# A change to a kernel

A Trainium2 kernel in raw Bass. Each change is traced through the code before it is run; then its result is given, and at the end why.

## The inputs

From the reference program:

~~~python
D_MODEL = 2048
BATCH = 1
SEQ = 256
DEPTH = 1
N_MIXERS = 3
HEAD_DIM = 64
N_HEADS = D_MODEL // HEAD_DIM
BRANCH = N_HEADS * HEAD_DIM
N_KV_A = N_HEADS // 8
KV_A = N_KV_A * HEAD_DIM
WINDOW = 128
BLOCK = 128
NORM_EPS = 1e-6
NEG = -1e30
A_COLS = BRANCH + 2 * KV_A + BRANCH
B_COLS = 4 * BRANCH
C_COLS = 4 * BRANCH + N_HEADS
HEAD_DIM_2 = 128
MOBA_HEADS = 8
MOBA_BLOCK = 256
MOBA_TOPK = 3
DSA_HEADS = 8
IDX_HEADS = 16
IDX_DIM = 64
DSA_TOPK_MAX = 256
D_FF = 4 * D_MODEL
ROPE_THETA = 10000.0
Q_CHUNK = 32
RMS_EPS = 1e-6
MOBA_W = MOBA_HEADS * HEAD_DIM_2
DSA_W = DSA_HEADS * HEAD_DIM_2
IN_SIZES = (3 * MOBA_W, 3 * DSA_W, IDX_HEADS * IDX_DIM, IDX_DIM, IDX_HEADS, D_MODEL, D_MODEL)
D_IN = 3 * MOBA_W + 3 * DSA_W + IDX_HEADS * IDX_DIM + IDX_DIM + IDX_HEADS + 2 * D_MODEL
_drawn_inputs = setup_inputs
def setup_inputs(seed=0):
    out = dict(first_inputs(seed))
    for name, value in second_inputs(seed + 1).items():
        if name != "x":
            out[name + "_2"] = value
    return out
def setup_inputs(seed=0):
    import zlib
    import numpy as np
    out = dict(_drawn_inputs(seed))
    spreads = {}
    factors = {'g_post': 2.715,
     'g_pre_mix_2': 2.948,
     'g_post_mix_2': 65.128,
     'g_pre_ffn_2': 69.134,
     'g_post_ffn_2': 120.921}
    for name, (base, spread) in spreads.items():
        noise = np.random.default_rng([zlib.crc32(name.encode()), seed]).standard_normal(out[name].shape)
        drawn = base * np.exp(spread * noise) if base else spread * noise
        out[name] = __import__('jax').numpy.asarray(drawn.astype(out[name].dtype))
    for name, factor in factors.items():
        out[name] = (out[name] * factor).astype(out[name].dtype)
    return out
~~~

## The kernel

This version passes the check below. Parts that the changes do not touch are left out, as marked.

~~~python
from contextlib import ExitStack
import numpy as np
import concourse.bass as bass
from concourse import mybir
F32 = mybir.dt.float32
F32R = mybir.dt.float32r
ALU = mybir.AluOpType
ACT = mybir.ActivationFunctionType
AX = mybir.AxisListType
P = 128
D = 2048
SEQ = 256
T = SEQ // P
KT = D // P
CH = 512
KG = 2
QUAD = 32
QUADS = P // QUAD
MOVES = 16 * QUADS * QUADS
UNIT = KG * CH
SLOTS = 4
UPT = KT // KG
# ... lines 23 to 26 left out
HEADS_A = 32
DH_A = 64
KV_A = 4
GROUP_A = HEADS_A // KV_A
KV_COLS = KV_A * DH_A
WINDOW = 128
MASK_W = P + SEQ
# ... lines 34 to 45 left out
SCALE_A = DH_A ** -0.5
# ... lines 47 to 49 left out
FAR = 1e34
LOWEST = -3.4e38
PICKED = -3.0e38
PICKED_BELOW = -2.0e38
TURN_KV, TURN_Q, TURN_ZQ, TURN_Z_LAST, TURN_OUT = 0, 1, 2, 8, 9
TURN_QI, TURN_KI, TURN_QI_2, TURN_GRP, TURN_GATE, TURN_YAB, TURN_YAB_LAST = 13, 14, 15, 16, 28, 30, 39
# ... lines 56 to 64 stand in the diff
WARM_FIRST = 11
X_AFTER, X_AFTER_Q = {6: 0, 7: 1}, {0: 2, 1: 3}
SQUARES_AT = {5: ((0, 0), (1, 0)), 6: ((0, 1), (1, 1)), 7: ((0, 2),)}
SQUARES_AT_Q = {0: ((1, 2),), 1: ((0, 3), (1, 3))}
INDEX_AT = {2: (0, 1), 3: (2, 3), 4: (4, 5, 6, 7), 5: (8, 9), 6: (10, 11, 12, 13), 7: (14, 15)}
C_ID = 0
C_ONE = C_ID + P
C_DIST = C_ONE + P
C_CAUSAL = C_DIST + MASK_W
C_SLOPE = C_CAUSAL + MASK_W
# ... lines 75 to 82 left out
def shape_constants():
# ... lines 84 to 90 left out
    out[:, C_DIST:C_DIST + MASK_W] = np.where(seen, -dist / SCALE_A, -FAR)
    out[:, C_CAUSAL:C_CAUSAL + MASK_W] = np.where(dist >= 0, 0.0, MASKED)
# ... lines 93 to 102 left out
def two_block_kernel(nc, x_in, x_t_in, w_in_a, w_out_a, w_ada, w_in_2, w_moba, w_dsa, w_o, w_ff1, w_ff2,
                     b_ada, g_post, g_post_mix, g_post_ffn, sinks, vecs_in, consts_in, out):
    ctx = ExitStack()
    with ctx:
        def sb(name, shape, dt=F32, on=ctx):
            return on.enter_context(nc.sbuf_tensor(name, shape, dt))
        def sem(name):
            return ctx.enter_context(nc.semaphore(name))
# ... lines 111 to 118 left out
        acc_a = sb("acc_a", [P, D])
        acc_b = sb("acc_b", [P, D])
# ... lines 121 to 137 left out
        with ExitStack() as a:
            o_gated_t = sb("o_gated_t", [P, KT, SEQ], on=a)
            o_t = sb("o_t", [P, GROUP_A // 2, SEQ], on=a)
# ... lines 141 to 143 left out
            v1_cur = sb("v1_cur", [P, T, DH_A], on=a)
            q1_tok = sb("q1_tok", [P, T, CH], on=a)
            q1_t = sb("q1_t", [P, GROUP_A // 2, SEQ], on=a)
            bias1 = sb("bias1", [P, 2, MASK_W], on=a)
            s1 = sb("s1", [P, 2, MASK_W], on=a)
            p1_t = sb("p1_t", [P, 2, MASK_W], on=a)
            z_silu = sb("z_silu", [P, T, CH], on=a)
            slope_cur = sb("slope_cur", [P, GROUP_A], on=a)
            sink_cur = sb("sink_cur", [P, GROUP_A], on=a)
            sink = sb("sink", [P, HEADS_A], on=a)
            sink_sc = sb("sink_sc", [P, HEADS_A], on=a)
            sink_raw_cur = sb("sink_raw_cur", [P, GROUP_A], on=a)
            m1 = sb("m1", [P, 2, T], on=a)
            sink_e = sb("sink_e", [P, GROUP_A, T], on=a)
            neg_cur = sb("neg_cur", [P, GROUP_A, T], on=a)
            l_cur = sb("l_cur", [P, GROUP_A, T], on=a)
# ... lines 160 to 164 left out
        with ExitStack() as a:
# ... lines 166 to 168 left out
            with ExitStack() as a2:
# ... lines 170 to 177 left out
                masks = sb("masks", [P, 2, MASK_W], on=a2)
# ... lines 179 to 193 left out
        f_tok = acc_b[:, 0:T * CH].rearrange("p (t n) -> p t n", t=T)
# ... lines 195 to 199 left out
        p_blk = post_gain[:, 0:4 * MASK_W]
# ... lines 201 to 203 left out
        f_blk = acc_b[:, T * CH:2 * T * CH]
# ... lines 205 to 207 left out
        ident = consts[:, C_ID:C_ID + P]
        dist8 = consts[:, C_DIST:C_DIST + MASK_W]
        causal = consts[:, C_CAUSAL:C_CAUSAL + MASK_W]
        ones = consts[:, C_ONE:C_ONE + P]
        banks = [ctx.enter_context(nc.psum_tensor(f"bank{n}", [P, CH], F32)) for n in range(8)]
        PAIR_A, PAIR_B = 0, 1
        pair = [banks[0:2], banks[2:4]]
        SCORES, TURNED, OUTS = 4, 6, 7
        def index_bank(h):
            return pair[PAIR_A][h % 2] if h // 2 % 2 == 0 else banks[SCORES + h % 2]
# ... lines 218 to 270 left out
        kv_cur_ready = sem("kv_cur_ready")
        heads_cur = sem("heads_cur")
        sink_scaled = sem("sink_scaled")
        bias_ready = sem("bias_ready")
        s1_ready = sem("s1_ready")
        s1_seen = sem("s1_seen")
# ... lines 277 to 282 stand in the diff
        o1_kept = sem("o1_kept")
        sink_exp = sem("sink_exp")
        l1_step = sem("l1_step")
        z_sig = sem("z_sig")
        o_gated = sem("o_gated")
        og_turned = sem("og_turned")
# ... lines 289 to 340 left out
        ADA_OUT_UNITS = [(n, s) for n, slots in enumerate(ADA_OUT) for s in slots]
        ADA_WO_UNITS = [(n, s) for n, slots in enumerate(ADA_WO) for s in slots]
# ... lines 343 to 349 left out
        def gate_quarter(q):
            return acc_a[:, q * CH:(q + 1) * CH]
# ... lines 352 to 362 left out
        def two(ap, k=2):
            return ap.rearrange("p (k n) -> p k n", k=k)
# ... lines 365 to 386 left out
        def move_p(eng, j, i):
            eng.dma_start(p_back[j * QUAD:(j + 1) * QUAD, i * MASK_W:(i + 1) * MASK_W],
                          p_blk[i * QUAD:(i + 1) * QUAD, j * MASK_W:(j + 1) * MASK_W]).then_inc(p2_moved, 16)
        @block.sync
        def _(sp):
            def load(turn, s, src, first=False):
                if not first:
                    sp.wait_ge(lo_ready, unit_of(turn, s) - SLOTS + 1)
                dst = two(raw[:, s % SLOTS, :], src.shape[1])[:, :, 0:src.shape[2]]
                sp.dma_start(dst, src).then_inc(raw_loaded[s % SLOTS], 16)
# ... lines 397 to 460 left out
            def read_y(c):
                blocks = y_home[bass.ds(c, 1), :, :].rearrange("o (i f) (j n) -> (o j) f i n", i=QUADS, j=QUADS)
                dst = y_t[:, bass.ds(c * (CH // P), CH // P), :].rearrange("p b n -> p (b n)")
                dst = dst.rearrange("p (i n) -> p i n", i=QUADS)
                sp.wait_ge(y_written, c * 16 + 16)
                for j in range(QUADS):
                    sp.dma_start(dst[j * QUAD:(j + 1) * QUAD], blocks[j]).then_inc(y_loaded, 16)
# ... lines 468 to 483 left out
            def read_f(c):
                blocks = f_home[bass.ds(c, 1), :, :].rearrange("o (i f) (j n) -> (o j) f i n", i=QUADS, j=QUADS)
                dst = f_t[:, bass.ds(c * (T * CH), T * CH)].rearrange("p (i n) -> p i n", i=QUADS)
# ... lines 487 to 489 left out
                for j in range(QUADS):
                    sp.dma_start(dst[j * QUAD:(j + 1) * QUAD], blocks[j]).then_inc(f_loaded, 16)
# ... lines 492 to 520 left out
        def _(pool):
# ... lines 522 to 556 left out
            pool.memset(s1[:, 0, 0:P], 0.0).then_inc(zeros_ready, 1)
# ... lines 558 to 640 left out
        def _(act):
            def split(turn, s, first=False):
# ... lines 643 to 646 left out
                act.activation(used(w_hi, turn, s), used(raw, turn, s), ACT.Copy).then_inc(hi_ready, 1)
            def norm_squares(r, t, junk):
                for c in range(CHUNKS):
                    act.wait_ge(x_new, ((r - 1) * T + t) * CHUNKS + c + 1)
                    act.activation(junk[:, t, c * CH:(c + 1) * CH], x[:, t, c * CH:(c + 1) * CH], ACT.Square,
                                   accum_out=x_sq_part[:, t, c:c + 1]).then_inc(x_squared, 1)
            def first_squares(t, c):
                act.wait_ge(x_loaded[c], 16)
                act.activation(y1[:, t, c * CH:(c + 1) * CH], x[:, t, c * CH:(c + 1) * CH], ACT.Square,
                               accum_out=x_sq_part[:, t, c:c + 1]).then_inc(x_squared, 1)
# ... lines 657 to 662 left out
            def back_root(r):
                act.wait_ge(x_stat, X_STATS[r] + 5)
                act.wait_ge(x_squared, T * CHUNKS * (r + 1))
                act.activation(x_rstd[:, 1:2], x_sq_part[:, 1, CHUNKS - 1:CHUNKS], ACT.Sqrt, bias=x_sq[:, 1:2],
                               scale=1.0 / D).then_inc(x_root, 1)
            def norm_row(r):
                act.wait_ge(rstd_spread, r)
                act.activation(rstd_row[:, :], pair[PAIR_B][0][:, 0:SEQ], ACT.Copy).then_inc(rstd_row_ready, 1)
            def norm_hi(r, s):
# ... lines 672 to 675 left out
                for kk in range(KG):
                    k = KG * s + kk
                    act.wait_ge(n_scaled, KT * (r - 1) + k + 1)
                    act.activation(h_hi[:, k, :], norm_tmp[:, s % 2, kk * SEQ:(kk + 1) * SEQ], ACT.Identity,
                                   bias=pre_shift[:, k:k + 1]).then_inc(n_rounded, 1)
# ... lines 681 to 688 left out
            def first_hi_of(k):
                act.activation(h_hi[:, k, :], x_t[:, k, :], ACT.Copy, scale=vecs[:, V_PRE + k:V_PRE + k + 1])\
# ... lines 691 to 695 left out
            def first_turn(turn):
                for s in range(FIRST_BY_K):
                    for kk in range(KG):
# ... lines 699 to 705 left out
                        act.activation(w_hi[:, s, w], raw[:, s, w], ACT.Copy).then_inc(hi_ready if kk else first_hi, 1)
# ... lines 707 to 712 left out
            def load_exp():
                act.activation(root_one[:, :], root_one[:, :], ACT.Exp)
            def load_sqrt():
                act.activation(root_one[:, :], root_one[:, :], ACT.Sqrt)
            def round_sum(n, part, units):
# ... lines 718 to 720 left out
                act.activation(sum_hi[:, n % 2, :], part, ACT.Copy).then_inc(sum_hi_ready, 1)
            def round_gate(n, q):
                round_sum(SUMS_GATE[n] + q, gate_quarter(q), GATE_UNITS[n])
            def y_roots(r, t, squares):
                act.wait_ge(y_stat, 2 * ((r - 1) * T + t) + 2)
                act.wait_ge(y_squared, squares)
                act.activation(y_rstd[:, t:t + 1], y_sq[:, t, CHUNKS - 1:CHUNKS], ACT.Sqrt, bias=y_var[:, t:t + 1],
                               scale=1.0 / D).then_inc(y_root, 1)
# ... lines 729 to 742 left out
            def round_h(src, s):
                act.activation(h_hi[:, KG * s:KG * s + KG, :], src[:, KG * s:KG * s + KG, :], ACT.Copy)\
                    .then_inc(h_hi_ready, 1)
            def round_y(s):
                act.activation(y_tokens_of(h_hi, s), y_blocks_of(s), ACT.Copy).then_inc(h_hi_ready, 1)
# ... lines 748 to 752 left out
            def square_y(p, t, turn, chunk, n, col, scratch):
                chunk_result(t, turn, chunk)
                act.wait_ge(y_squared, n)
                act.activation(scratch[:, :], pair[p][t][:, :], ACT.Square, accum_out=y_sq[:, t, col:col + 1])\
                    .then_inc(y_squared, 1)
            act.dma_start(vecs[:, :], vecs_in).then_inc(vecs_loaded, 16)
            act.sem_inc(y_squared, 1)
            act.sem_inc(og_ready, T)
            act.wait_ge(zeros_ready, 1)
            act.activation(root_one[:, :], s1[:, 0, 0:1], ACT.Sigmoid)
            act.wait_ge(vecs_loaded, 16)
            first_turn(TURN_KV)
            def keep_kv(t):
# ... lines 766 to 769 left out
                act.activation(q1_tok[:, t, :].rearrange("p (h r d) -> p h r d", h=KV_A, r=2),
                               kv[:, 0:KV_COLS].rearrange("p (h d) -> p h d", h=KV_A).unsqueeze(2)
                               .to_broadcast([P, KV_A, 2, DH_A]), ACT.Copy, scale=x_rstd[:, t:t + 1]).then_inc(kv_tok, 1)
                act.activation(v1[:, t, :], kv[:, KV_COLS:2 * KV_COLS], ACT.Copy, scale=x_rstd[:, t:t + 1])\
                    .then_inc(evicted[PAIR_A][t], 1)
            def keep_q1(turn):
                for t in range(T):
                    chunk_result(t, turn, turn)
                    act.activation(q1_tok[:, t, :], pair[PAIR_B][t][:, :], ACT.Copy, scale=x_rstd[:, t:t + 1])\
                        .then_inc(evicted[PAIR_B][t], 1)
            def turn_q1(i):
                act.wait_ge(k1_ready, T)
                for t in range(T):
                    act.wait_ge(evicted[PAIR_A][t], 1)
                    act.wait_ge(q1_turned, i * T + t + 1)
                    act.activation(q1_t[:, :, t * P:t * P + P], two(banks[TURNED + t][:, :], 4), ACT.Copy)\
# ... lines 786 to 814 stand in the diff
            def z_sigmoid(c, turn):
                for t in range(T):
                    chunk_result(t, turn, turn)
                    act.wait_ge(og_turned, c * T + t + 1)
                    act.activation(z_silu[:, t, :], pair[PAIR_A][t][:, :], ACT.Sigmoid, scale=x_rstd[:, t:t + 1])\
# ... lines 820 to 836 stand in the diff
                    first_squares(t, c)
                if s == 2:
                    load_sqrt()
                    norm_root()
                if s == 3:
                    act.wait_ge(ident_loaded, 16)
                    act.activation(ones_r[:, :], ones, ACT.Copy).then_inc(ones_ready, 1)
                if s in (3, 4):
                    keep_kv(s - 3)
                if s == 6:
                    for t in range(T):
                        act.wait_ge(k1_turned, t + 1)
                        act.activation(k1_t[:, :, t * P:t * P + P], two(banks[TURNED + t][:, :], KV_A), ACT.Copy)\
# ... lines 850 to 853 left out
            with act.Fori(0, CHUNKS - 1) as i:
                for s in range(UPT):
                    split(i * 2 + TURN_ZQ, s + AHEAD)
                    attn1_slot(i, s, STEPS, SLOT_SUMS, SLOT_GATE)
                for s in range(UPT):
                    split(i * 2 + TURN_ZQ + 1, s + AHEAD)
                    attn1_slot(i, UPT + s, STEPS, SLOT_SUMS, SLOT_GATE)
                keep_q1(i * 2 + TURN_ZQ + 1)
            last = CHUNKS - 1
            for s in range(UPT):
                split(TURN_Z_LAST, s + AHEAD)
                attn1_slot(last, s, STEPS_LAST, SUMS_LAST, GATE_LAST)
# ... lines 866 to 870 left out
            for s in range(UPT):
                split(TURN_OUT, s + AHEAD)
                attn1_slot(last, UPT + s, STEPS_LAST, SUMS_LAST, GATE_LAST)
# ... lines 874 to 886 left out
            def keep_turned(count, dst, heads=4):
                for t in range(T):
                    act.wait_ge(i_turned, count + t + 1)
                    act.activation(dst[:, :, t * P:t * P + P], two(banks[TURNED + t][:, 0:heads * P], heads), ACT.Copy)\
                        .then_inc(i_t_ready, 1)
            def index_relu(h):
# ... lines 893 to 895 left out
                act.activation(s2[:, h % 2, :], index_bank(h)[:, 0:MASK_W], ACT.Relu).then_inc(i_relu, 1)
            ki_t = v2[:, 0:1, 0:SEQ]
            norm_turn(1, TURN_QI)
            for s in range(2 * UPT):
# ... lines 900 to 902 left out
                if s == 2 * UPT - 2:
                    act.wait_ge(mm_done, unit_of(TURN_KI, s) + 1)
                    act.activation(v2[0:KI_COLS, 1, 0:SEQ], pair[PAIR_B][0][0:KI_COLS, 0:SEQ], ACT.Copy)\
                        .then_inc(ki_copied, 1)
                    for t in range(T):
                        act.sem_inc(evicted[PAIR_B][t], 1)
            def attn2_exp(g, half):
                act.wait_ge(neg2_ready, g * 2 + half + 1)
                for k in (2 * half, 2 * half + 1):
                    act.activation(s2[:, k, 0:P], s2[:, k, 0:P], ACT.Exp, bias=m2[:, k, 0:1], scale=SCALE_2,
                                   accum_out=l2[:, k, 0:1])
                    act.activation(s2[:, k, P:MASK_W], s2[:, k, P:MASK_W], ACT.Exp, bias=m2[:, k, 1:2],
                                   scale=SCALE_2, accum_out=l2[:, k, 1:2]).then_inc(p2_ready, 1)
            def attn2_out(g):
                for b in range(2):
                    act.wait_ge(o2_ready, g * 2 + b + 1)
                    act.activation(o_hi[:, bass.ds(g * 4 + 2 * b, 2), :], two(banks[TURNED + b][:, :]), ACT.Copy)\
                        .then_inc(o2_hi, 1)
            def group_rest(g, heads=None):
# ... lines 922 to 927 left out
                for t in range(T):
                    chunk_result(t, g * 3 + TURN_GRP + 2, g * 3 + TURN_GRP + 2)
                    act.activation(v2[:, t, :], pair[PAIR_B][t][:, :], ACT.Copy).then_inc(evicted[PAIR_B][t], 1)
# ... lines 931 to 947 left out
            def keep_gate(n, c, turn, chunk):
                dst = (gate_a, gate_b)[n]
                for t in range(T):
# ... lines 951 to 954 left out
                    act.activation(dst[:, t, :], pair[n][t][:, :], ACT.Sigmoid).then_inc(evicted[n][t], 1)
# ... lines 956 to 1015 left out
            def round_f(c, b):
                act.wait_ge(f_loaded, c * (16 * QUADS) + 16 * QUADS)
                act.activation(tokens_of(h_hi, b), blocks_of(c), ACT.Copy).then_inc(f_hi_ready, 1)
# ... lines 1019 to 1038 left out
            for n, (t, c) in enumerate(LAST_BANKS):
# ... lines 1040 to 1043 left out
                if c == CHUNKS - 1:
                    act.wait_ge(y_squared, 4 * CHUNKS + n + 2)
                    act.wait_ge(y_stat, 4 * T + 2 * t + 2)
                    act.activation(y_rstd[:, t:t + 1], y_sq[:, t, c:c + 1], ACT.Sqrt, bias=y_var[:, t:t + 1],
                                   scale=1.0 / D).then_inc(y_root, 1)
        @block.vector
        def _(dve):
# ... lines 1051 to 1064 left out
            def ada_first(m, n, acc, k):
                add_ada(m + n, n % 4, acc, k, n % 2, (m + n - n % 4) * 4 + 16)
# ... lines 1067 to 1139 left out
            def norm_lo(r, s):
                for kk in range(KG):
# ... lines 1142 to 1144 left out
                    ins = dve.scalar_tensor_tensor(h_lo[:, k, :], src, pre_shift[:, k:k + 1],
                                                   h_hi[:, k, :].bitcast(F32), ALU.add, ALU.subtract)
                    if k == 0:
                        ins.then_inc(h_front_ready, 1)
                ins.then_inc(h_lo_ready, 1)
# ... lines 1150 to 1210 left out
            def gate_gain(n, q, bank):
# ... lines 1212 to 1214 left out
                dve.tensor_tensor(part, banks[bank][:, :], part, ALU.mult).then_inc(gain_ready, 1)
# ... lines 1216 to 1224 left out
            dve.sem_inc(s1_masked, 2)
            dve.sem_inc(o1_kept, 1)
            dve.sem_inc(y_tok_ready, T)
            dve.sem_inc(f_blocked, T)
            dve.sem_inc(o2_kept, 1)
# ... lines 1230 to 1235 left out
            dve.tensor_scalar(sink_sc[:, :], sink[:, :], 1.0 / SCALE_A, None, ALU.mult).then_inc(sink_scaled, 1)
            def set_heads(i):
                dve.tensor_copy(slope_cur[:, :], consts[:, bass.ds(i * GROUP_A + C_SLOPE, GROUP_A)])
                dve.tensor_copy(sink_raw_cur[:, :], sink[:, bass.ds(i * GROUP_A, GROUP_A)])
                dve.tensor_copy(sink_cur[:, :], sink_sc[:, bass.ds(i * GROUP_A, GROUP_A)]).then_inc(heads_cur, 1)
            def attn1_scores(i, j):
# ... lines 1242 to 1248 stand in the diff
                for t, (c0, c1) in enumerate(((0, P), (P, MASK_W))):
                    ins = dve.tensor_tensor_reduce(s1[:, j % 2, c0:c1], banks[SCORES + j % 2][:, c0:c1],
                                                   bias1[:, j % 2, c0:c1], 1.0, LOWEST, ALU.add, ALU.max,
                                                   m1[:, j % 2, t:t + 1])
                ins.then_inc(s1_masked, 1)
                dve.wait_ge(s1_masked, h + 3)
                dve.tensor_scalar(neg_cur[:, j, :], m1[:, j % 2, :], sink_cur[:, j:j + 1], -SCALE_A, ALU.max, ALU.mult)\
                    .then_inc(neg1_ready, 1)
            def sums1(i):
                dve.wait_ge(p1_ready, i * GROUP_A + GROUP_A)
                dve.tensor_tensor(sink_e[:, :, :], neg_cur[:, :, :],
                                  sink_raw_cur[:, :].unsqueeze(2).to_broadcast([P, GROUP_A, T]), ALU.add)\
# ... lines 1261 to 1266 left out
            def gate_o(i):
                dve.wait_ge(sink_exp, i + 1)
                dve.tensor_tensor(l_cur[:, :, :], l_cur[:, :, :], sink_e[:, :, :], ALU.add).then_inc(l1_step, 1)
                dve.wait_ge(l1_step, i * 3 + 2)
                dve.reciprocal(l_cur[:, :, :], l_cur[:, :, :]).then_inc(l1_step, 1)
                gate_z(i)
                dve.wait_ge(l1_step, i * 3 + 3)
                for t in range(T):
                    dve.wait_ge(evicted[PAIR_A][t], i + 2)
                    part = z_silu[:, t, :].rearrange("p (j d) -> p j d", d=DH_A)
# ... lines 1277 to 1293 stand in the diff
                    gate_o(i)
            for s in range(UPT):
                split(TURN_Q, s + AHEAD)
                if s == 2:
                    norm_stats()
                if s == 6:
                    dve.wait_ge(consts_loaded, 16)
                    dve.wait_ge(sink_scaled, 1)
# ... lines 1302 to 1319 stand in the diff
                if s >= 4:
                    ada_first(40, s - 4, acc_b, 6 + (s - 4) // 2)
                if s >= 2:
                    low_h(o_gated_t, s - 2, 0)
            for n in range(CHUNKS - 1):
                for s in range(UPT):
                    if n == 0:
                        attn1_slot(last, UPT + s, STEPS_LAST, SUMS_LAST, GATE_LAST, TURN_OUT)
# ... lines 1328 to 1334 left out
                    if s in ADA_OUT[n]:
                        n_ada = ADA_OUT_UNITS.index((n, s))
                        if n_ada < 4:
                            ada_first(44, n_ada, acc_a, 14 + n_ada // 2)
                        else:
                            ada_first(48, n_ada - 4, acc_b, 8 + (n_ada - 4) // 2)
# ... lines 1341 to 1345 left out
            def rope(src, rows, parts, stepped, use, t, n, heads, half, cos0, sin0):
# ... lines 1347 to 1361 left out
                for dst in rows:
                    ins = dve.tensor_tensor(dst, a, b, ALU.add)
                ins.then_inc(rot_ready, 1)
            def index_add(h):
# ... lines 1366 to 1368 left out
                for t, (c0, c1) in enumerate(((0, P), (P, MASK_W))):
                    base = (score if h else causal)[:, c0:c1]
                    ins = dve.scalar_tensor_tensor(score[:, c0:c1], s2[:, h % 2, c0:c1], w_idx[:, t, h:h + 1], base,
                                                   ALU.mult, ALU.add)
                ins.then_inc(i_added, 1)
            def top_round(r):
                if r:
                    dve.wait_ge(top_step, 2 * r)
                for t, (c0, c1) in enumerate(((0, P), (P, MASK_W))):
                    ins = dve.max(top8[:, t, :], score[:, c0:c1])
                ins.then_inc(top_step, 1)
                dve.wait_ge(top_step, 2 * r + 1)
                for t, (c0, c1) in enumerate(((0, P), (P, MASK_W))):
                    ins = dve.match_replace(score[:, c0:c1], top8[:, t, :], score[:, c0:c1], PICKED)
                ins.then_inc(top_step, 1)
# ... lines 1384 to 1394 left out
            for t in range(T):
                dve.wait_ge(ki_turned, t + 1)
                ki = banks[SCORES + t]
# ... lines 1398 to 1411 left out
            def turn_qk(g, n, dst):
                dve.wait_ge(rot_moved, g * (2 * MOVES - 2 * MOVES // QUADS) + (n + 1) * (MOVES - MOVES // QUADS))
                dve.wait_ge(rot_last, g * (2 * MOVES // QUADS) + (n + 1) * (MOVES // QUADS))
                for t in range(T):
                    dve.transpose(dst[:, :, t * P:(t + 1) * P], back[:, t]).then_inc(qk_ready, 1)
            def attn2_scores(g, half):
                for k in (2 * half, 2 * half + 1):
# ... lines 1419 to 1421 left out
                    dve.sem_inc(s2_seen, 1)
                    for t, (c0, c1) in enumerate(((0, P), (P, MASK_W))):
                        ins = dve.tensor_tensor_reduce(s2[:, k, c0:c1], banks[SCORES + k][:, c0:c1],
                                                       mask_cur[:, c0:c1], 1.0, LOWEST, ALU.add, ALU.max, m2[:, k, t:t + 1])
                    ins.then_inc(s2_masked, 1)
# ... lines 1427 to 1430 left out
            def attn2_norm(g):
# ... lines 1432 to 1434 left out
                for k in range(4):
                    dve.tensor_scalar(p_by_quad[:, k, 0], s2[:, k, 0:P].rearrange("p (j d) -> p j d", j=QUADS),
                                      l2_inv[:, k, 0:1], None, ALU.mult)
                    ins = dve.tensor_scalar(p_by_quad[:, k, 1:3],
                                            s2[:, k, P:MASK_W].rearrange("p (b j d) -> p b j d", b=2, j=QUADS),
                                            l2_inv[:, k, 1:2], None, ALU.mult)
                ins.then_inc(p2_normed, 1)
# ... lines 1442 to 1657 left out
        def _(pe):
# ... lines 1659 to 1682 left out
            def mod_sums(bank, columns):
                for c in columns:
                    acc, k = (acc_a, acc_b)[c // KT], c % KT
                    ins = pe.matmul(bank[:, c:c + P], acc[:, k * P:(k + 1) * P], ones, start=True, stop=True)
                return ins
# ... lines 1688 to 1703 left out
            def turn_rows(src, t, n, dst, ready):
                for b in range(n):
                    ins = pe.transpose(dst[:, b * P:(b + 1) * P], src[:, t, b * P:(b + 1) * P], ident)
                ins.then_inc(ready, 1)
            def norm_turned(r, s):
# ... lines 1709 to 1711 left out
                for kk in range(KG):
                    for t in range(T):
                        k = KG * s + kk
                        ins = pe.transpose(banks[SCORES + s % 4][:, kk * SEQ + t * P:kk * SEQ + (t + 1) * P],
                                           x[:, t, k * P:(k + 1) * P], ident)
                ins.then_inc(n_turned, 1)
# ... lines 1718 to 1731 left out
            def norm_turn(r, turn, p, use, h):
# ... lines 1733 to 1738 left out
                for t in range(T):
                    ins = pe.matmul(pair[PAIR_B][0][:, t * P:(t + 1) * P], ones, rstd_diag[:, t, :],
                                    start=True, stop=True)
                ins.then_inc(rstd_spread, 1)
# ... lines 1743 to 1752 left out
            def idle_products(n):
                for _ in range(n):
                    pe.matmul(banks[OUTS][:, 0:P], s1[:, 0, 0:P], s1[:, 0, 0:P], start=True, stop=True)
# ... lines 1756 to 1768 left out
            def rows(n, bank):
                if n == 0:
                    pe.wait_ge(ones_ready, 1)
                pe.wait_ge(sum_hi_ready, n + 1)
                pe.matmul(banks[bank][:, :], ones_r[:, :], sum_hi[:, n % 2, :], start=True, stop=False)
                pe.wait_ge(sum_lo_ready, n + 1)
                pe.matmul(banks[bank][:, :], ones_r[:, :], sum_lo[:, :], start=False, stop=True)\
# ... lines 1776 to 1782 stand in the diff
            for s in range(UPT):
                chunk_unit(TURN_Q, s, PAIR_B, 0)
                if s == 5:
                    pe.wait_ge(ident_loaded, 16)
                    for t in range(T):
                        pe.wait_ge(kv_tok, t + 1)
                        turn_rows(q1_tok, t, KV_A, banks[TURNED + t], k1_turned)
            def turn_q1(i):
                pe.wait_ge(og_ready, i * T + T)
                for t in range(T):
                    pe.wait_ge(evicted[PAIR_B][t], i + 1)
                    turn_rows(q1_tok, t, 4, banks[TURNED + t], q1_turned)
            def scores1_pair(i, k):
                if k == 0:
                    pe.wait_ge(q1_t_ready, i * T + T)
                    pe.wait_ge(kv_cur_ready, i * 2 + 2)
                pe.wait_ge(s1_masked, i * GROUP_A + k + 2)
                lanes = (slice(0, DH_A), slice(DH_A, 2 * DH_A))
                for n, lane in enumerate(lanes):
                    pe.matmul(banks[SCORES + n][:, 0:P], q1_t[lane, k // 2, 0:P], k1_cur[lane, 0:P],
                              start=True, stop=True)
# ... lines 1804 to 1837 stand in the diff
            def attn1_slot(i, n, steps, turn):
                if n == 1:
                    turn_q1(i)
                for k, at in enumerate(steps):
                    if at == n:
                        attn1(i, k)
                if n == turn:
                    turn_og(i)
            pe.wait_ge(k1_ready, T)
            with pe.Fori(0, CHUNKS - 1) as i:
                for s in range(UPT):
                    chunk_unit(i * 2 + TURN_ZQ, s, PAIR_A, i + 1)
                    attn1_slot(i, s, STEPS, SLOT_TURN)
                for s in range(UPT):
                    chunk_unit(i * 2 + TURN_ZQ + 1, s, PAIR_B, i + 1)
                    attn1_slot(i, UPT + s, STEPS, SLOT_TURN)
            last = CHUNKS - 1
            for s in range(UPT):
                chunk_unit(TURN_Z_LAST, s, PAIR_A, CHUNKS)
                attn1_slot(last, s, STEPS_LAST, TURN_LAST)
            for n in range(CHUNKS - 1):
                for s in range(UPT):
                    chunk_unit(TURN_OUT + n, s, (n + 1) % 2, CHUNKS + (n + 1) // 2, H_OUT)
                    if n == 0:
                        attn1_slot(last, UPT + s, STEPS_LAST, TURN_LAST)
            residual_turn(1, TURN_QI - 1, PAIR_A, CHUNKS + 2)
            ki_t = v2[:, 0:1, 0:SEQ]
            def turn_index(n, blocks):
                for t in range(T):
                    pe.wait_ge(rot_ready, n * T + t + 1)
                    turn_rows(rot_key if n == 1 else rot, t, blocks, banks[TURNED + t], i_turned)
            def index_pair(h):
# ... lines 1870 to 1878 left out
                for n, lane in enumerate(lanes):
                    pe.matmul(index_bank(h + n)[:, 0:P], q[lane, 0:P], ki_t[lane, 0, 0:P], start=True, stop=True)
                for n, lane in enumerate(lanes):
                    pe.matmul(index_bank(h + n)[:, P:MASK_W], q[lane, P:SEQ], ki_t[lane, 0, :],
                              start=True, stop=True).then_inc(i_scores, 1)
            def key_unit(s):
# ... lines 1885 to 1893 left out
                if k == KT - 1:
                    pe.sem_inc(front_done, 1)
            def turn_key():
                pe.wait_ge(ki_copied, 1)
                for t in range(T):
                    pe.transpose(banks[SCORES + t][:, 0:KI_COLS],
                                 v2[0:KI_COLS, 1, t * P:(t + 1) * P], ident[0:KI_COLS, 0:KI_COLS]).then_inc(ki_turned, 1)
# ... lines 1901 to 1909 left out
            def attn2_scores(g):
                pe.wait_ge(qk_ready, (g + 1) * 2 * T)
                pe.wait_ge(o2_kept, g * 2 + 1)
                for k in range(4):
                    bank = banks[SCORES + k]
                    pe.matmul(bank[:, 0:P], q2_t[:, k, 0:P], k2_t[:, k, 0:P], start=True, stop=True)
                    pe.matmul(bank[:, P:MASK_W], q2_t[:, k, P:SEQ], k2_t[:, k, :], start=True, stop=True)\
                        .then_inc(s2_ready, 1)
            def attn2_out(g):
# ... lines 1919 to 1921 left out
                for k in range(4):
                    head = slice(k * DH_2, (k + 1) * DH_2)
                    out_ap = banks[TURNED + k // 2][:, k % 2 * SEQ:k % 2 * SEQ + SEQ]
                    pe.matmul(out_ap, v2[:, 0, head], p2_t[:, k, 0:SEQ], start=True, stop=False)
                    mm = pe.matmul(out_ap[:, P:SEQ], v2[:, 1, head], p2_t[:, k, SEQ:MASK_W], start=False, stop=True)
# ... lines 1927 to 1964 left out
            def out_units(c):
                for s in range(UPT):
                    p = s // (UPT // 2)
                    at = s % (UPT // 2)
# ... lines 1969 to 2087 left out
~~~

## The check

Each version is built for the chip and then run in the instruction-level simulator with its race detector on. The run must end, and the outputs must be finite and agree with the reference within bounds. A version can fail by a data race, a semaphore race, a deadlock, NaN or inf, wrong values, a read of memory that it has not written, or a refusal by the build. The simulator fills memory that was never written with NaN and refuses most reads of bytes that still belong to an earlier tile. The race detector takes semaphore waits and drains, with what follows from them, as order. Queue order serves between TensorE's matmuls and transposes, except in the row-tile case below; on another engine it does not order a compute instruction's write after an earlier compute instruction's read, whatever the distance. It also counts as data races, when nothing orders them, two engines on one PSUM bank and 32-partition quadrant, reads included; two matmuls from different row tiles of one tiling mode into one bank and quadrant; and two Pool instructions in which different Q7 cores both read or both write the same 16 partitions, the cores being counted from each operand's start partition. A wait on an engine's compute instruction covers its earlier compute instructions. Most reads of SBUF or PSUM bytes last written under another tensor's name are refused, padding included.

## Change 1, to the kernel above

~~~diff
--- before.py
+++ after.py
@@ -56,9 +56,12 @@
 TURN_WO, TURN_FF1, TURN_FF2, TURNS = 40, 44, 60, 76
 CHUNK_GATE, CHUNK_YAB, CHUNK_WO, CHUNK_FF1 = 28, 30, 44, 48
 CHUNKS = D // CH
-STEPS = (2, 3, 4, 5, 6, 7, 8, 9, 10, 11)
+PAIRS_A = GROUP_A // 2
+STEPS = (2, 4, 6, 8, 10, 12)
 SLOT_SUMS, SLOT_GATE, SLOT_TURN = 10, 12, 14
-STEPS_LAST = (2, 3, 4, 5, 6, 7, 8, 9, 10, 10)
+STEPS_LAST = (2, 4, 6, 8, 10, 11)
+ADA_ROWS_0, ADA_GAIN_0 = (4, 5, 6, 7), tuple(range(8, 16))
+ADA_ROWS, ADA_GAIN = (0, 1, 2, 4), (6, 8, 9, 10, 11, 13, 14, 15)
 SUMS_LAST, GATE_LAST, TURN_LAST = 10, 10, 12
 ADA_FIRST, ADA_AHEAD = 64, 2
 FIRST_BY_K = 3
@@ -277,6 +280,9 @@
         s1_masked = sem("s1_masked")
         neg1_ready = sem("neg1_ready")
         p1_ready = sem("p1_ready")
+        p1_t_flat = p1_t[:, :, :].rearrange("p k n -> p (k n)")
+        def out_half(step):
+            return banks[OUTS][:, step % 2 * SEQ:step % 2 * SEQ + SEQ]
         p1_turned = sem("p1_turned")
         p1_t_ready = sem("p1_t_ready")
         o1_ready = sem("o1_ready")
@@ -786,29 +792,33 @@
                         .then_inc(q1_t_ready, 1)
                 act.activation(k1_cur[:, :], k1_t[:, bass.ds(i, 1), :], ACT.Copy).then_inc(kv_cur_ready, 1)
                 act.activation(v1_cur[:, :, :], v1[:, :, bass.ds(i * DH_A, DH_A)], ACT.Copy).then_inc(kv_cur_ready, 1)
-            def attn1_out(i, b):
-                act.wait_ge(o1_ready, i * 2 + b + 1)
-                act.activation(o_t[:, 2 * b:2 * b + 2, :], two(banks[OUTS][:, :]), ACT.Copy).then_inc(o1_kept, 1)
             def bias(i, j):
                 if j == 0:
                     act.wait_ge(heads_cur, i + 1)
                 act.wait_ge(s1_masked, i * GROUP_A + j + 1)
                 act.activation(bias1[:, j % 2, :], dist8, ACT.Copy, scale=slope_cur[:, j:j + 1]).then_inc(bias_ready, 1)
-            def attn1(i, k):
-                if k + 1 < GROUP_A:
-                    bias(i, k + 1)
-                if k < GROUP_A:
-                    act.wait_ge(neg1_ready, i * GROUP_A + k + 1)
-                    act.activation(s1[:, k % 2, 0:P], s1[:, k % 2, 0:P], ACT.Exp, bias=neg_cur[:, k, 0:1], scale=SCALE_A,
-                                   accum_out=l_cur[:, k, 0:1])
-                    act.activation(s1[:, k % 2, P:MASK_W], s1[:, k % 2, P:MASK_W], ACT.Exp, bias=neg_cur[:, k, 1:2],
-                                   scale=SCALE_A, accum_out=l_cur[:, k, 1:2]).then_inc(p1_ready, 1)
-                if 1 <= k <= GROUP_A:
-                    act.wait_ge(p1_turned, i * GROUP_A + k + 2)
-                    act.activation(p1_t[:, (k - 1) % 2, :], banks[TURNED][:, 0:MASK_W], ACT.Copy)\
-                        .then_inc(p1_t_ready, 1)
-                if k == 5:
-                    attn1_out(i, 0)
+            def attn1_exp(i, k):
+                act.wait_ge(neg1_ready, i * GROUP_A + k + 1)
+                act.activation(s1[:, k % 2, 0:P], s1[:, k % 2, 0:P], ACT.Exp, bias=neg_cur[:, k, 0:1], scale=SCALE_A,
+                               accum_out=l_cur[:, k, 0:1])
+                act.activation(s1[:, k % 2, P:MASK_W], s1[:, k % 2, P:MASK_W], ACT.Exp, bias=neg_cur[:, k, 1:2],
+                               scale=SCALE_A, accum_out=l_cur[:, k, 1:2]).then_inc(p1_ready, 1)
+            def attn1_front(i, m):
+                if 1 <= m <= PAIRS_A:
+                    act.wait_ge(p1_turned, i * PAIRS_A + m + 1)
+                    act.activation(p1_t_flat[:, 0:CH], banks[TURNED][:, :], ACT.Copy)
+                    act.activation(p1_t_flat[:, CH:2 * MASK_W], out_half(m + 1), ACT.Copy).then_inc(p1_t_ready, 1)
+                if m < PAIRS_A:
+                    attn1_exp(i, 2 * m)
+                if m >= 2:
+                    act.wait_ge(o1_ready, i * PAIRS_A + m - 1)
+                    act.activation(o_t[:, m - 2, :], out_half(m), ACT.Copy).then_inc(o1_kept, 1)
+            def attn1_back(i, m):
+                if m < PAIRS_A:
+                    attn1_exp(i, 2 * m + 1)
+                    if m + 1 < PAIRS_A:
+                        for n in range(2):
+                            bias(i, 2 * m + 2 + n)
             def sink_share(i):
                 act.wait_ge(l1_step, i * 3 + 1)
                 act.activation(sink_e[:, :, :], sink_e[:, :, :], ACT.Exp).then_inc(sink_exp, 1)
@@ -820,17 +830,18 @@
                         .then_inc(z_sig, 1)
             def attn1_slot(i, n, steps, sums, gate):
                 if n == 0:
-                    bias(i, 0)
+                    for j in range(2):
+                        bias(i, j)
                 if n == 1:
                     turn_q1(i)
-                for k, at in enumerate(steps):
-                    if at == n:
-                        attn1(i, k)
+                for m, at in enumerate(steps):
+                    if at + 1 == n:
+                        attn1_front(i, m)
+                    if at + 2 == n:
+                        attn1_back(i, m)
                 if n == sums:
                     sink_share(i)
                     z_sigmoid(i, i * 2 + TURN_ZQ)
-                if n == gate:
-                    attn1_out(i, 1)
             for s in range(UPT):
                 split(TURN_Q, s + AHEAD)
                 for t, c in SQUARES_AT_Q.get(s, ()):
@@ -1242,7 +1253,7 @@
                 h = i * GROUP_A + j
                 dve.wait_ge(bias_ready, h + 1)
                 dve.wait_ge(s1_ready, h + 1)
-                dve.wait_ge(p1_turned, h + 1)
+                dve.wait_ge(p1_turned, i * PAIRS_A + j // 2 + 1)
                 if j == 0:
                     dve.wait_ge(heads_cur, i + 1)
                 dve.sem_inc(s1_seen, 1)
@@ -1277,17 +1288,20 @@
                     inv = l_cur[:, :, t:t + 1].to_broadcast([P, GROUP_A, DH_A])
                     dve.tensor_tensor(part, part, inv, ALU.mult).then_inc(o_gated, 1)
             def gate_turned(i):
-                dve.wait_ge(o1_kept, i * 2 + 3)
+                dve.wait_ge(o1_kept, (i + 1) * PAIRS_A + 1)
                 for t in range(T):
                     tokens = slice(t * P, (t + 1) * P)
                     dve.wait_ge(og_turned, i * T + T + t + 1)
                     dve.tensor_tensor(o_gated_t[:, bass.ds(i * 4, 4), tokens], two(banks[TURNED + t][:, :], 4),
                                       o_t[:, :, tokens], ALU.mult).then_inc(og_ready, 1)
             def attn1_slot(i, n, steps, sums, gate, turn):
-                for k, at in enumerate(steps[0:GROUP_A]):
-                    if at == n:
-                        attn1_scores(i, k)
+                for m, at in enumerate(steps[0:PAIRS_A]):
+                    if at + 1 == n:
+                        attn1_scores(i, 2 * m)
                 split(turn, n % UPT + AHEAD)
+                for m, at in enumerate(steps[0:PAIRS_A]):
+                    if at + 1 == n:
+                        attn1_scores(i, 2 * m + 1)
                 if n == sums:
                     sums1(i)
                 if n == gate:
@@ -1302,18 +1316,22 @@
                     set_heads(0)
                 if s % 2:
                     ada_first(0, s // 2, acc_a, s // 4)
-            with dve.Fori(0, CHUNKS - 1) as i:
-                for s in range(UPT):
-                    attn1_slot(i, s, STEPS, SLOT_SUMS, SLOT_GATE, i * 2 + TURN_ZQ)
-                    if s >= 4:
-                        ada_first(i * 12 + 4, s - 4, acc_b, i * 2 + (s - 4) // 2)
-                for s in range(UPT):
-                    attn1_slot(i, UPT + s, STEPS, SLOT_SUMS, SLOT_GATE, i * 2 + TURN_ZQ + 1)
-                    if UPT + s == SLOT_GATE:
+            def attn1_turns(i, rows_at, gain_at):
+                for n in range(2 * UPT):
+                    attn1_slot(i, n, STEPS, SLOT_SUMS, SLOT_GATE, i * 2 + TURN_ZQ + n // UPT)
+                    if n == SLOT_GATE:
                         set_heads(i + 1)
-                    if UPT + s == SLOT_TURN + 1:
+                    if n == SLOT_TURN + 1:
                         gate_turned(i)
-                    ada_first(i * 12 + 8, s, acc_a, i * 4 + 2 + s // 2)
+                    if n in rows_at:
+                        at = rows_at.index(n)
+                        ada_first(i * 12 + 4, at, acc_b, i * 2 + at // 2)
+                    if n in gain_at:
+                        at = gain_at.index(n)
+                        ada_first(i * 12 + 8, at, acc_a, i * 4 + 2 + at // 2)
+            attn1_turns(0, ADA_ROWS_0, ADA_GAIN_0)
+            with dve.Fori(1, CHUNKS - 1) as i:
+                attn1_turns(i, ADA_ROWS, ADA_GAIN)
             last = CHUNKS - 1
             for s in range(UPT):
                 attn1_slot(last, s, STEPS_LAST, SUMS_LAST, GATE_LAST, TURN_Z_LAST)
@@ -1776,7 +1794,7 @@
                     .then_inc(sum_rows, 1)
             for credit in (og_turned,):
                 pe.sem_inc(credit, T)
-            pe.sem_inc(p1_turned, 2)
+            pe.sem_inc(p1_turned, 1)
             pe.wait_ge(zeros_ready, 1)
             idle_products(WARM_FIRST)
             first_turn(TURN_KV, PAIR_A)
@@ -1804,34 +1822,34 @@
                 for n, lane in enumerate(lanes):
                     pe.matmul(banks[SCORES + n][:, P:MASK_W], q1_t[lane, k // 2, P:SEQ], k1_cur[lane, :],
                               start=True, stop=True).then_inc(s1_ready, 1)
-            def outs1_pair(i, j):
-                if j % 4 == 0:
-                    pe.wait_ge(o1_kept, i * 2 + j // 4 + 1)
-                at = j // 2 % 2 * SEQ
+            def outs1_pair(i, m):
+                pe.wait_ge(p1_t_ready, i * PAIRS_A + m - 1)
+                if m >= 3:
+                    pe.wait_ge(o1_kept, i * PAIRS_A + m - 1)
+                out = out_half(m)
                 lanes = (slice(0, DH_A), slice(DH_A, 2 * DH_A))
                 for n, lane in enumerate(lanes):
-                    pe.matmul(banks[OUTS][lane, at:at + SEQ], v1_cur[:, 0, :], p1_t[:, n, 0:SEQ],
-                              start=True, stop=False)
+                    pe.matmul(out[lane, :], v1_cur[:, 0, :], p1_t[:, n, 0:SEQ], start=True, stop=False)
                 for n, lane in enumerate(lanes):
-                    ins = pe.matmul(banks[OUTS][lane, at + P:at + SEQ], v1_cur[:, 1, :], p1_t[:, n, SEQ:MASK_W],
-                                    start=False, stop=True)
-                if j % 4 == 2:
-                    ins.then_inc(o1_ready, 1)
-            def attn1(i, k):
-                if k < GROUP_A and k % 2 == 0:
-                    scores1_pair(i, k)
-                if k >= 2:
-                    pe.wait_ge(p1_t_ready, i * GROUP_A + k - 1)
-                if k >= 3 and k % 2:
-                    outs1_pair(i, k - 3)
-                if 1 <= k <= GROUP_A:
-                    pe.wait_ge(p1_ready, i * GROUP_A + k)
-                    for b in range(3):
-                        ins = pe.transpose(banks[TURNED][:, b * P:(b + 1) * P],
-                                           s1[:, (k - 1) % 2, b * P:(b + 1) * P], ident)
-                    ins.then_inc(p1_turned, 1)
+                    ins = pe.matmul(out[lane, P:SEQ], v1_cur[:, 1, :], p1_t[:, n, SEQ:MASK_W], start=False, stop=True)
+                ins.then_inc(o1_ready, 1)
+            def turn_pair(i, m):
+                pe.wait_ge(p1_ready, i * GROUP_A + 2 * m)
+                if m >= 2:
+                    pe.wait_ge(p1_t_ready, i * PAIRS_A + m - 1)
+                for b in range(6):
+                    dst = banks[TURNED][:, b * P:(b + 1) * P] if b < 4 else out_half(m + 1)[:, (b - 4) * P:(b - 3) * P]
+                    ins = pe.transpose(dst, s1[:, b // 3, b % 3 * P:(b % 3 + 1) * P], ident)
+                ins.then_inc(p1_turned, 1)
+            def attn1(i, m):
+                if m < PAIRS_A:
+                    scores1_pair(i, 2 * m)
+                if m >= 2:
+                    outs1_pair(i, m)
+                if 1 <= m <= PAIRS_A:
+                    turn_pair(i, m)
             def turn_og(c):
-                pe.wait_ge(o1_kept, c * 2 + 3)
+                pe.wait_ge(o1_kept, (c + 1) * PAIRS_A + 1)
                 for t in range(T):
                     pe.wait_ge(o_gated, c * T + t + 1)
                     turn_rows(z_silu, t, 4, banks[TURNED + t], og_turned)
~~~

### Trace

1. The diff, in order:
- Constants: PAIRS_A = 4; STEPS = (2,4,6,8,10,12), STEPS_LAST = (2,4,6,8,10,11); new ada slot tuples.
- Helpers: p1_t_flat views p1_t as 768 columns; out_half(step) is 256 columns of bank 7.
- ACT: attn1_out and attn1 become attn1_exp, attn1_front (p1_t copies, exp, o_t keep) and attn1_back (exp, biases).
- ACT slots: two biases at slot 0, front at at+1, back at at+2.
- DVE: the p1_turned threshold, the o1_kept threshold, two scores around split at at+1, and ada moved earlier for i >= 1.
- PE: p1_turned starts at 1; outs1_pair, turn_pair, attn1 and turn_og are counted by pairs.

2. Layout of the turned pair. `dst = banks[TURNED]... if b < 4 else out_half(m + 1)`: blocks 0..3 fill 512 columns of bank 6, and blocks 4 and 5 fill 256 columns of one half of bank 7. The sources are s1[:, 0] blocks 0-2 and s1[:, 1] blocks 0-2. ACT copies bank 6 to flat 0:512 and the half to flat 512:768. Head 1 therefore starts at flat 384 = MASK_W, which is p1_t[:, 1, 0]. All 768 columns are written before outs reads them. Both copies are ScalarE reads of PSUM in F32, which is legal.

3. p1_turned. PE gives 1, then one per turn, so after turn (i,m) it is 4i+m+1. ACT front waits `i * PAIRS_A + m + 1`, exact. DVE head j waits 4i+j//2+1. Head 0 at i=0 needs 1; head 6 needs 4, turn 3, which read heads 4 and 5; head 0 at i=1 needs 5, turn 4 of i=0. Each time s1 is overwritten only after its transpose. The same chain (neg1_ready, exp, p1_ready, turn) orders the m1 rewrite after its earlier read on DVE.

4. p1_t_ready and the rewrite of p1_t. Front m adds one, giving 4i+m. outs(m) waits 4i+m-1, front m-1: m=2 needs 1, m=5 needs 4. Could front m overwrite p1_t while outs(m) reads it? PE issues outs(m) before turn_pair(m), and front waits for that turn; a wait covers earlier PE instructions. Across iterations, front (1,1) follows turn (1,1), itself behind outs (0,5).

5. Bank 7, shared by outs, spare transposes and ACT reads. At m=1 the turn writes half 0; front 1 reads it, giving p1_t_ready 1. At m=2 outs waits 1, then writes half 0, and the turn writes half 1. Front 2 waits that turn, reads half 1, then keeps half 0 after `o1_ready >= 1`, giving o1_kept 2. At m=3 outs waits p1_t_ready 2 and o1_kept 2, so ACT has finished both reads before PE touches the bank. At m=4 outs needs o1_kept 3, at m=5 it needs 4; these are keep 3 and keep 4. The missing wait at m=2 concerns a bank already cleared by front 1, with no keep in front 1. The bank × quadrant collision rule is met throughout.

6. Entry and exit of banks 6 and 7. turn_q1 writes both (TURNED+1 is OUTS), and scores at k=0 waits `q1_t_ready >= i*T+T`, hence ACT has drained them before turn 1. turn_og waits 4(i+1)+1: 5 at i=0, 17 at the last, equal to 1 + 4 keeps per group. Keep 5 follows front 4 on ACT, so bank 6's reads are also complete. DVE's gate_turned waits the same total before reading o_t.

7. Accumulation bits. The Trainium skill's PSUM page says a start clears the bank's bits per written quadrant, and fp32 transposes behave as writes. Could turn_pair's transposes clear bits while outs is open? outs finishes its start=False products before turn_pair begins. The two lanes use quadrants 0-1 and 2-3, so the second start does not clear the first's bits. The second products add on columns 128:256, whose bits the first just set.

8. Scores and biases. s1_masked starts at 2. The PE pair 2m waits 8i+2m+2: at m=1 that is 4, both previous heads masked. bias(j) waits 8i+j+1, head j-2 masked, which frees bias1[:, j%2]. Slot 0 does biases 0 and 1; back m=0..2 does the pairs 2-3, 4-5, 6-7: eight in all, so bias_ready h+1 is always reached. bias(1) has no heads_cur wait of its own but follows bias(0) on ACT. set_heads at slot 12 follows sums1, whose p1_ready wait covers the last use of slope and sink.

9. Circular waits. For m=3: PE slot 8 turn 3 needs p1_ready 6; exp 5 is ACT back(2) at slot 8; it needs neg 5, DVE slot 7. DVE scores 6 at slot 9 needs turn 3; ACT front 3 at slot 9 needs it too, then exp 6. Exp 7 is ACT slot 10, and DVE sums1 at slot 10 waits 8; ACT then runs sink_share in the same slot after back(3). For the last group, PE slot 10 turn 4 needs exp 7, ACT slot 10; PE slot 11 outs 5 needs front 4 and keep 4, ACT slot 11; PE slot 12 turn_og needs keep 5, ACT slot 12, whose o1_ready 16 comes from slot 11. No edge points to a later slot. DVE scores preceding split is safe because the needed PE slot is one back, while splits run AHEAD.

10. Initial counts. o1_kept has DVE's 1 plus ACT's. Could two ACT keeps stand in for DVE's credit at threshold 2? Keep 3 needs outs 3, behind that threshold; only one keep can exist, so the count is definite.

11. Ada. i=0 keeps slots 4-7 and 8-15 in the same order. For i=1, rows go to 0,1,2,4 and gain to 6,8,9,10,11,13,14,15: 4 + 8 calls, same arguments and order. Wait values are unchanged, e.g. unit 16 needs 16*4+16 = 80. The buffer for unit 16 frees when unit 12 is added, in the earlier iteration. The queue that issues these loads stands in left-out lines; whether its issue point trails DVE slot 0 cannot be traced. The split comes first within a slot, which helps the raw loads stay ahead.

12. Weighing. The riskiest new access is a transpose into the spare half of bank 7 beside ACT's reads; it closes with `pe.wait_ge(p1_t_ready, i * PAIRS_A + m - 1)` and `pe.wait_ge(o1_kept, i * PAIRS_A + m - 1)`. The unseen ada load schedule is the remaining doubt. The forecast is that the version passes.

Verdict before the run: it passes the check (chance of passing: 80 in 100).

### Result

The version passed the check. It also gave the right result on a Trainium2 chip.

## Why change 1 passed

A near version failed with a data race:

~~~text
PsumBankConflict: PSUM bank conflict (core 0): PE WRITE(bank7) and the earlier Activation READ(bank7) both use PSUM bank 7, partitions 0-31, and nothing orders them: the earlier instruction is Activation instruction #94 and engine PE is only synchronized with Activation instructions through #91.
Prior Instruction I-2305 : ACT Activation wait:S[o1_ready]>=R[Activation_tmp_2302] out=[dt.float32@o_t_set:[[1024, 128], [1, 256]]] in=[dt.float32@bank7_set:[[512, 128], [1, 256]], 0, 1, 0] func=ActivationFunctionType.Copy  update:S[o1_kept]++1
[cut]
~~~

From that version to this one:

~~~diff
--- before.py
+++ after.py
@@ -1825,4 +1825,6 @@
             def outs1_pair(i, m):
                 pe.wait_ge(p1_t_ready, i * PAIRS_A + m - 1)
+                if m >= 3:
+                    pe.wait_ge(o1_kept, i * PAIRS_A + m - 1)
                 out = out_half(m)
                 lanes = (slice(0, DH_A), slice(DH_A, 2 * DH_A))
@@ -1836,6 +1838,4 @@
                 if m >= 2:
                     pe.wait_ge(p1_t_ready, i * PAIRS_A + m - 1)
-                if m >= 3:
-                    pe.wait_ge(o1_kept, i * PAIRS_A + m - 1)
                 for b in range(6):
                     dst = banks[TURNED][:, b * P:(b + 1) * P] if b < 4 else out_half(m + 1)[:, (b - 4) * P:(b - 3) * P]
~~~

The easiest place to break is the start of `outs1_pair` at m = 3. `attn1_front` at m = 2 copies the spare half and raises `p1_t_ready`. It then issues two Exp activations, and only after them reads `out_half(2)` into `o_t`, raising `o1_kept`. At m = 3 PE writes `out_half(3)`. That is the other half, but the same bank 7 and the same quadrants.

`pe.wait_ge(o1_kept, i * PAIRS_A + m - 1)` asks for 2 at i = 0: DVE's credit plus that keep. m = 4 asks for 3 and m = 5 for 4. At m = 2 no keep of the group is pending, and the `p1_t_ready` wait covers front 1's read.

The near version had this wait only in `turn_pair`, after the outs products. Its message names an Activation read of bank 7 that updates `o1_kept`, #94, with PE synchronized through #91. The copy that raises `p1_t_ready`, two Exps and the keep fit #91 to #94. The PE write is likely the first product of m = 3; the message does not name it.

The deciding rule, in the check's text and the Trainium skill's PSUM page, is that two engines may not touch one bank and quadrant unordered, whatever the columns. The near version's effect on a chip: not run.

The trace in hindsight. The forecast was right. Step 5 decided it: it treated bank 7 as one resource and matched keeps 2, 3 and 4 to thresholds 2, 3 and 4 before the outs products. Steps 3, 4, 6 and 10 recount correctly: `p1_turned` 4i+m+1, `p1_t_ready` 4i+m, final `o1_kept` 17.

One sentence is false as written: step 11's "The split comes first within a slot". In slots at + 1 (3, 5, 7 and 9) DVE's `attn1_slot` issues `attn1_scores(i, 2 * m)` before `split`, as step 9 says; the split precedes the pair's second head and the `ada_first` calls. The verdict does not rest on it. 

Step 11 rested on left-out lines, the loads' queue and the body of `add_ada`; step 9 used `AHEAD`, whose value is not printed. The pass settles both doubts for the simulator, and the correct chip run shows no hang there. Step 8 left the `sink_raw_cur` read inside `sums1` unclosed; `dve.wait_ge(sink_exp, i + 1)` in `gate_o`, before `set_heads`, orders it.

To carry over. When two uses share a PSUM bank and quadrant by halves, check that every writer on one engine, not only the last in the step, is ordered after the other engine's latest read of either half. A semaphore raised by an earlier instruction of the reading engine does not cover a later read.
